# A change to a kernel

A Trainium2 kernel in raw Bass. Each change is traced through the code before it is run; then its result is given, and at the end why.

## The inputs

From the reference program:

~~~python
D_MODEL = 1024
BATCH = 1
SEQ = 256
DEPTH = 2
CHUNK = 64
N_MEM = 256
EPS = 1e-6
MASK_VALUE = -1e30
D_MIX = D_MODEL
HG_HEADS = 4
HG_DIM = D_MIX // 4 // HG_HEADS
D_A = HG_HEADS * HG_DIM
D_B = D_MIX // 4
CONV_W = 3
CONV_GROUPS = 4
D_C = D_MIX - D_A - D_B
MLA_HEADS = 8
MLA_V = D_C // MLA_HEADS
MLA_NOPE = 64
MLA_ROPE = 32
Q_LORA = D_MODEL // 4
KV_LORA = D_MODEL // 8
ROPE_THETA = 10000.0
Q_BLOCK = 128
SPLIT_SIZES = (D_A, D_A, D_A, D_A, D_B, D_B, D_B, Q_LORA, KV_LORA, MLA_ROPE)
D_IN = 4 * D_A + 3 * D_B + Q_LORA + KV_LORA + MLA_ROPE
XA_HEADS = 4
XA_DIM = D_MODEL // XA_HEADS
N_GROUPS = 4
EXPERTS_PER_GROUP = 8
N_EXPERTS = N_GROUPS * EXPERTS_PER_GROUP
TOP_K = 2
D_EXPERT = D_MODEL // 4
kernel_name = 'hybrid_chunk_causal_block'
~~~

The reference program's inputs, by name, type and shape:

~~~text
x: float32 [1, 256, 1024]
mem: float32 [1, 256, 1024]
positions: int32 [1, 256]
norm_mix: float32 [2, 1024]
w_in: float32 [2, 1024, 2208]
hgrn_lower_bounds: float32 [2, 256]
hgrn_norm: float32 [2, 64]
conv_w: float32 [2, 3, 256]
conv_norm: float32 [2, 256]
mla_q_norm: float32 [2, 256]
mla_w_uq: float32 [2, 256, 768]
mla_kv_norm: float32 [2, 128]
mla_w_ukv: float32 [2, 128, 1024]
mla_out_norm: float32 [2, 512]
w_out: float32 [2, 1024, 1024]
norm_cross: float32 [2, 1024]
norm_mem: float32 [2, 1024]
xa_wq: float32 [2, 1024, 1024]
xa_wk: float32 [2, 1024, 1024]
xa_wv: float32 [2, 1024, 1024]
xa_wo: float32 [2, 1024, 1024]
norm_ffn: float32 [2, 1024]
router_group_w: float32 [2, 1024, 4]
router_group_b: float32 [2, 4]
router_expert_w: float32 [2, 4, 1024, 8]
router_expert_b: float32 [2, 4, 8]
expert_w_gate: float32 [2, 32, 1024, 256]
expert_w_up: float32 [2, 32, 1024, 256]
expert_w_down: float32 [2, 32, 256, 1024]
final_norm: float32 [1024]
~~~

## The kernel

This version passes the check below. Parts that the changes do not touch are left out, as marked.

~~~python
from contextlib import ExitStack
import numpy as np
import concourse.bass as bass
from concourse import mybir
F32 = mybir.dt.float32
I32 = mybir.dt.int32
U8 = mybir.dt.uint8
ALU = mybir.AluOpType
ACT = mybir.ActivationFunctionType
AX = mybir.AxisListType
P = 128
L = 2
S = 256
D = 1024
T = S // P
KC = D // P
# ... lines 17 to 20 left out
MH, NOPE, ROPE, MV = 8, 64, 32, 64
# ... lines 22 to 26 left out
NE = NG * EG
FE = 256
SLOTS = 32
QUAD = 4
RING = 6
UNIT = 4096
LEVELS = 5
UNIT_DMAS = 1
LOADED = 16 * UNIT_DMAS
# ... lines 36 to 46 left out
UNIT_NUMBER = {unit[0]: n for n, unit in enumerate(UNITS)}
KEYS_VALUES = [unit[0] for unit in UNITS[:8]]
FIRST_KEYS_VALUES = KEYS_VALUES[:7]
OTHERS = [unit[0] for unit in UNITS[8:]]
# ... lines 51 to 55 left out
UNIT_AT = [0]
for _n in range(len(UNITS)):
    UNIT_AT.append(UNIT_AT[-1] + P * unit_width(_n))
QUADS_PER_STEP = 1
UNITS_PER_QUAD = 6
STEP_UNITS = QUADS_PER_STEP * UNITS_PER_QUAD
DRAIN = 6
EARLY = 6
EARLY_QUAD = 1
EARLY_ORDER = ((0, 1, 3, 2, 4), (0, 1, 5, 3, 2, 4))
assert STEP_UNITS % RING == 0
MOE_STEPS = NE // QUAD // QUADS_PER_STEP
EXPERT_UNITS = NE // QUAD * UNITS_PER_QUAD
QUADS = MOE_STEPS * QUADS_PER_STEP
NEXT_IN_QUAD, NEXT_BEHIND_LAYER = {2: "xk0", 3: "xk1", 4: "xk2", 5: "xk3", 6: "xv0", 7: "xv1"}, ["xv2"]
def units_in_use_order(lay):
    out = []
    for q in range(QUADS):
        ups = {QUADS - 1: 3, DRAIN - 1: 6}.get(q, 4)
        out += [(lay, q * UNITS_PER_QUAD + n) for n in range(ups)]
        if lay == 0 and q in NEXT_IN_QUAD:
            out.append((1, NEXT_IN_QUAD[q]))
        out += [(lay, q * UNITS_PER_QUAD + n) for n in range(ups, 6)]
    return out
def place_units(lay):
    buffers, last_in_ring, last_in_early = {}, [-1] * RING, []
    first_early = (EARLY_QUAD + 1) * UNITS_PER_QUAD - len(EARLY_ORDER[lay])
    for at, unit in enumerate(units_in_use_order(lay)):
        k = unit[1]
        if unit[0] == lay and first_early <= k < (EARLY_QUAD + 1) * UNITS_PER_QUAD:
            buffer = EARLY_ORDER[lay][k - first_early]
        elif unit[0] == lay and last_in_early and last_in_early[0][0] <= last_in_ring[0]:
            buffer = last_in_early.pop(0)[1]
        else:
            buffers[unit] = None
            last_in_ring = last_in_ring[1:] + [at]
            continue
        buffers[unit] = buffer
        if buffer in LOADED_AGAIN[lay]:
            last_in_early.append((at, buffer))
    return buffers
LOADED_AGAIN = ((0, 1, 3, 4), (0, 1, 2, 3, 4, 5))
PLACED = [place_units(lay) for lay in range(L)]
EARLY_USES = [(lay, k, PLACED[lay][lay, k]) for lay in range(L) for k in range(EXPERT_UNITS) if PLACED[lay][lay, k] is not None]
LAST_IN_QUADS = NEXT_IN_QUAD[QUADS - 1]
def early_buffer(lay, k):
    return PLACED[lay][lay, k]
def early_use(lay, k):
# ... lines 104 to 110 stand in the diff
    return max(m for m in range(n) if EARLY_USES[m][2] == EARLY_USES[n][2]) + 1
def units_of_quads(lay, quads):
    return [unit for unit in units_in_use_order(lay) if unit[0] == lay and unit[1] // UNITS_PER_QUAD in quads or unit[0] != lay
            and next(q for q in NEXT_IN_QUAD if NEXT_IN_QUAD[q] == unit[1]) in quads]
def expert_ring_units(lay, quads):
    return [unit for unit in units_of_quads(lay, quads) if PLACED[lay][unit] is None]
RING_ORDER, LATER_ROUNDS_AT = [(0, name) for name in FIRST_KEYS_VALUES + OTHERS], []
for _lay in range(L):
    RING_ORDER += expert_ring_units(_lay, range(DRAIN))
    LATER_ROUNDS_AT.append(len(RING_ORDER))
    RING_ORDER += expert_ring_units(_lay, range(DRAIN, QUADS))
    if _lay == 0:
        RING_ORDER += [(1, name) for name in NEXT_BEHIND_LAYER + OTHERS]
RING_AT = {unit: n for n, unit in enumerate(RING_ORDER)}
# ... lines 125 to 138 left out
def shape_tables():
# ... lines 140 to 152 left out
    half = ROPE // 2
    freq = np.float32(10000.0) ** (-np.arange(half, dtype=np.float32) * np.float32(2.0) / np.float32(ROPE))
    put("invfreq", freq[i % half][:, None])
    sine = i // ROPE % 2 == 1
    put("sinsign", np.where(sine & (i % ROPE < half), -1.0, 1.0)[:, None])
# ... lines 158 to 167 left out
    return t, m.reshape(P, LEVELS * P)
# ... lines 169 to 197 left out
def hybrid_trunk(nc, tables, level_masks, a, out):
    with ExitStack() as ctx:
        def sb(name, shape, dt=F32, stack=ctx):
            return stack.enter_context(nc.sbuf_tensor(name, shape, dt))
        def sem(name):
            return ctx.enter_context(nc.semaphore(name))
        ring = [sb(f"ring{n}", [P, UNIT]) for n in range(RING)]
        early = [None] * EARLY
        early[4] = sb("early4", [P, UNIT])
        early[5] = sb("early5", [P, UNIT])
        h = early[4][:, 0:T * D].rearrange("p (t d) -> p t d", t=T)
        qT = early[4][:, T * D:UNIT].rearrange("p (c s) -> p c s", c=KC)
# ... lines 210 to 237 left out
        with ExitStack() as st:
            for n in (2, 3, 1, 0):
                early[n] = sb(f"early{n}", [P, UNIT], F32, st)
# ... lines 241 to 244 left out
        EARLY_REST = 2 * UNIT
# ... lines 246 to 277 left out
        with ExitStack() as st:
# ... lines 279 to 281 left out
            yy = sb("yy", [P, D], F32, st)
            sel = sb("sel", [P, T, QUAD, SLOTS], F32, st)
            comb = sb("comb", [P, T, QUAD, SLOTS], F32, st)
            hid = sb("hid", [P, FE], F32, st)
            turned = states.rearrange("p a b s -> p (a b) s")
            rt = turned.rearrange("p c s -> p (c s)")
# ... lines 288 to 294 left out
        bank = [ctx.enter_context(nc.psum_tensor(f"bank{n}", [P, 512], F32)) for n in range(8)]
        def sums(t, n):
            return bank[4 + 2 * t + n]
# ... lines 298 to 307 left out
        of_experts = ["rounds", "sel_written", "comb_written", "m_gather", "m_up", "m_turn", "m_down", "m_scatter",
                      "xt_ready", "silu", "hid_ready", "turned", "ya_ready", "yv_ready"]
        EXPERTS = [{n: sem(f"{n}{lay}") for n in of_experts} for lay in range(L)]
        LATER_ROUNDS = [{n: sem(f"later_{n}{lay}") for n in of_experts + ["places_moved"]} for lay in range(L)]
        h_moved = sem("h_moved")
        h_back = sem("h_back")
        next_gained = sem("next_gained")
        unit_in = [sem(f"unit_in{n}") for n in range(RING)]
        early_in = [sem(f"early_in{n}") for n in range(EARLY)]
        unit_free = sem("unit_free")
        early_free = sem("early_free")
        memT_in = [sem(f"memT_in{n}") for n in range(2)]
        first_half_in = sem("first_half_in")
        mem_in = sem("mem_in")
        x_in = sem("x_in")
        xT_in = sem("xT_in")
        tables_in = sem("tables_in")
        params_in = sem("params_in")
        masks_in = sem("masks_in")
        positions_in = sem("positions_in")
        mem_sumsq = sem("mem_sumsq")
# ... lines 329 to 352 left out
        def _(sp):
            issued = sp.alloc_register("issued")
            sp.reg_mov(issued, 0)
            sp.sem_inc(sp_took, 1)
            def expert_unit(lay, k, dst):
                return dst[:, :], expert_units[bass.ds(lay * EXPERT_UNITS + k, 1)].rearrange("u p x -> p (u x)")
            def load_early(lay, n):
                behind = len(EARLY_ORDER[lay]) - EARLY_ORDER[lay].index(n)
                dst, src = expert_unit(lay, (EARLY_QUAD + 1) * UNITS_PER_QUAD - behind, early[n])
                sp.dma_start(dst, src).then_inc(early_in[n], 16)
            def load_half_early(lay, n, half):
                behind = len(EARLY_ORDER[lay]) - EARLY_ORDER[lay].index(n)
                dst, src = expert_unit(lay, (EARLY_QUAD + 1) * UNITS_PER_QUAD - behind, early[n])
                x = slice(half * UNIT // 2, (half + 1) * UNIT // 2)
                sp.dma_start(dst[:, x], src[:, x]).then_inc(early_in[n], 16)
            def static_unit(base, n):
# ... lines 369 to 371 left out
                if before == "xout0":
                    sp.wait_ge(pe_job, INDEX[of, "xo3"] + 1)
                    load_early(of, 2)
                if before == 0:
                    load_half_early(of, 4, 1)
                    sp.wait_ge(M["normed"], in_layer(of, "normed", 6))
                    sp.wait_ge(h_moved, 2 * T * (of + 1))
                    load_half_early(of, 4, 0)
                sp.wait_ge(unit_free, base + (n + 1))
# ... lines 381 to 387 left out
                if isinstance(name, int):
                    dst, src = expert_unit(lay, name, ring[slot])
                else:
                    k = UNIT_NUMBER[name]
                    dst = ring[slot][:, 0:unit_width(k)]
                    src = fixed_units[lay:lay + 1, UNIT_AT[k]:UNIT_AT[k + 1]].rearrange("l (p x) -> p (l x)", p=P)
                sp.dma_start(dst, src).then_inc(unit_in[slot], 16)
            def load_again(lay, k):
# ... lines 396 to 402 stand in the diff
                        static_unit(base, RING_AT[unit])
                    elif unit[1] >= (EARLY_QUAD + 1) * UNITS_PER_QUAD:
                        load_again(lay, unit[1])
            def step_units(base, lay, j):
                for u in range(STEP_UNITS):
                    slot = (LATER_ROUNDS_AT[lay] + u) % RING
                    sp.wait_ge(unit_free, base + (LATER_ROUNDS_AT[lay] + u + 1))
                    dst, src = expert_unit(lay, j * STEP_UNITS + u, ring[slot])
                    sp.dma_start(dst, src).then_inc(unit_in[slot], 16)
            sp.wait_ge(unit_free, 1)
            first = fixed_units[0, UNIT_AT[0]:UNIT_AT[1]].rearrange("(p h x) -> p h x", p=P, h=2)
            for n in range(2):
                half = slice(n * KC // 2 * S, (n + 1) * KC // 2 * S)
                sp.dma_start(memN.rearrange("p c s -> p (c s)")[:, half], a["mem_turned"][:, half]).then_inc(memT_in[n], 16)
                sp.dma_start(ring[0][:, half], first[:, n]).then_inc(first_half_in if n == 0 else unit_in[0], 16)
            static_unit(0, 1)
            sp.dma_start(kT.rearrange("p c s -> p (c s)").rearrange("p (t d) -> p t d", t=T),
                         a["mem"].rearrange("b (t p) d -> p (b t) d", p=P)).then_inc(mem_in, 16)
            sp.dma_start(tab[:, :], tables[:, :]).then_inc(tables_in, 16)
            sp.dma_start(h[:, :, :], a["x"].rearrange("b (t p) d -> p (b t) d", p=P)).then_inc(x_in, 16)
            static_unit(0, 2)
            sp.dma_start(uT.rearrange("p c s -> p (c s)"), a["x_turned"][:, :]).then_inc(xT_in, 16)
            for lay in range(L):
                base = 0 if lay == 0 else sp.snap(issued)
                if lay:
                    quads_units(base, lay - 1, range(DRAIN, QUADS))
# ... lines 429 to 431 left out
                sp.wait_ge(sp_rounds, lay + 1)
                r = sp.value_load(rounds_i[0:1, 0:1], min_val=1, max_val=8)
                sp.sem_inc(sp_took, 1)
                with sp.If(r > 1):
                    with sp.Fori(1, r):
                        with sp.Fori(0, MOE_STEPS) as j2:
                            base_j = sp.snap(issued)
                            step_units(base_j, lay, j2)
                            sp.reg_add(issued, issued, STEP_UNITS)
            base = sp.snap(issued)
            quads_units(base, L - 1, range(DRAIN, QUADS))
            rows_out = out.rearrange("b (t p) d -> p (b t) d", p=P)
            for t in range(T):
                sp.wait_ge(first_scaled, t + 1)
                sp.dma_start(rows_out[:, t, 0:D // 2], result[:, t, 0:D // 2]).then_inc(stored, 16)
                sp.wait_ge(second_scaled, t + 1)
                sp.dma_start(rows_out[:, t, D // 2:D], result[:, t, D // 2:D]).then_inc(stored, 16)
            sp.wait_ge(stored, 16 * 2 * T)
        @block.tensor
        def _(pe):
            ring_base = pe.alloc_register("ring_base")
            pe.reg_mov(ring_base, 0)
            pe.sem_inc(unit_free, RING)
# ... lines 455 to 458 left out
            def begin(name, of=None):
# ... lines 460 to 464 left out
                return bank[JOBS[n][3]]
            def opened(name):
                return bank[JOBS[INDEX[lay, name]][3]]
            def after(name):
                wait_emptied(lay, name)
            def wait_number(base, n):
                pe.wait_ge(unit_in[n % RING], base + LOADED * (n // RING + 1))
            def wait_unit(base, name, of=None):
                wait_number(base, RING_AT[lay if of is None else of, name])
            def transposes(prefix, src, t, halves=(0, 1)):
                pe.wait_ge(M["normed"], in_layer(lay, "normed", {"mix": 0, "cross": 2}[prefix] + t + 1))
                for n in halves:
                    o = begin(f"{prefix}_xt{2 * t + n}")
                    for c in range(4):
                        mm = pe.transpose(o[:, c * P:c * P + P], src[:, t, 4 * n + c], ident)
# ... lines 480 to 491 left out
            def level(lv):
                pe.wait_ge(M["levels_ready"], in_layer(lay, "levels_ready", lv + 1))
                halves = [begin(f"lv{lv}e"), begin(f"lv{lv}o")]
                for t in range(T):
                    for pair in range(2):
                        x = (t * 2 + pair) * P
                        for odd in range(2):
                            lo = CHUNK * odd
                            mm = pe.matmul(halves[odd][:, x:x + P], kl[lo:lo + HD, pair, t * P:t * P + P],
# ... lines 501 to 542 left out
            def free_unit(name, of=None):
                pe.wait_ge(pe_job, INDEX[lay if of is None else of, name] + 1)
                pe.sem_inc(unit_free, 1)
            def unit_memory(base, n, buffer, loads):
                if buffer is None:
                    wait_number(base, n)
                    return ring[n % RING]
                pe.wait_ge(early_in[buffer], LOADED * loads)
                return early[buffer]
            def freed(buffer):
                return unit_free if buffer is None else early_free
            def gather(E, q):
                pe.wait_ge(E["sel_written"], q + 1)
                for half in range(2):
                    for c in range(4):
                        for t in range(T):
                            mm = pe.matmul(bank[half][:, c * P:c * P + P], hn[:, t, half * 4 + c],
                                           sel[:, t].rearrange("p e s -> p (e s)"), start=(t == 0), stop=(t == T - 1))
                    mm.then_inc(E["m_gather"], 1)
            def gather_tile(t, half):
                for c in range(4):
                    mm = pe.matmul(bank[half][:, c * P:c * P + P], hn[:, t, half * 4 + c], sel[:, t].rearrange("p e s -> p (e s)"),
                                   start=(t == 0 and c == 0), stop=(t == T - 1), skip_group_check=(c > 0))
                return mm
            def up(E, q, base, units, free_before, part=range(4)):
                for n in part:
                    number, buffer, loads = units[n]
                    if n % 2 == 0:
                        pe.wait_ge(E["xt_ready"], q * 2 + (n // 2 + 1))
                    w = unit_memory(base, number, buffer, loads).rearrange("p (w e c f) -> p e w c f", e=QUAD, w=2, c=2)
                    for c in range(2):
                        for e in range(QUAD):
                            mm = pe.matmul(bank[2][32 * e:32 * e + 32, :], xT[:, 2 * n + c, 32 * e:32 * e + 32],
                                           w[:, e, :, c], start=(n == 0 and c == 0), stop=(n == 3 and c == 1), tile_position=(0, 32 * e))
                        if n == 0 and c == 0 and free_before is not None:
                            pe.wait_ge(E["m_down"], q * 2)
                            pe.sem_inc(free_before, 1)
                    if n == 3:
                        mm.then_inc(E["m_up"], 1)
                    else:
                        mm.then_inc(freed(buffer), 1)
            def turn(E, q, odd, free_up, behind_job=None):
                pe.wait_ge(E["hid_ready"], q + 1)
                if behind_job is not None:
                    free_unit(behind_job, 1)
                pe.sem_inc(free_up, 1)
                of_hid, of_comb = bank[2][:, 256 - 256 * odd:512 - 256 * odd], bank[2][:, 256 * odd:256 * odd + 256]
                for c in range(2):
                    pe.transpose(of_hid[:, c * P:c * P + P], hid[:, c * P:c * P + P], ident)
                pe.wait_ge(E["comb_written"], q + 1)
# ... lines 593 to 605 stand in the diff
                                           start=(c == 0), stop=(c == 1), tile_position=(0, 32 * e))
                        if n == 0 and c == 0 and behind_job is not None:
                            free_unit(behind_job, 1)
                        if n == 1 and c == 0:
                            pe.wait_ge(E["m_down"], q * 2 + 1)
                            pe.sem_inc(freed(units[0][1]), 1)
                    mm.then_inc(E["m_down"], 1)
            def add_rows(E, q, odd, t, n, last=False):
# ... lines 614 to 619 stand in the diff
            def last_down_and_scatter(E, base, units):
                q = QUADS - 1
# ... lines 622 to 630 stand in the diff
            def spread_rstd(n, diagonals):
                pe.matmul(bank[7][:, n * S:(n + 1) * S], tb("ones"), diagonals, start=True, stop=True).then_inc(rows_turned, 1)
            lay = 0
            o = begin("xk0")
            w = slot_view("xk0")
            for k in range(2):
                for c in range(KC):
                    if k == 0 and c % 2 == 0:
                        pe.wait_ge(mem_gained, c // 2 + 1)
                    if k == 0 and c == 0:
                        pe.wait_ge(first_half_in, LOADED)
# ... lines 642 to 662 left out
            for lay in range(L):
                E = EXPERTS[lay]
# ... lines 665 to 716 left out
                for c in range(KC):
                    rows = slice(2 * ROPE * (c % 2), 2 * ROPE * (c % 2) + 2 * ROPE)
                    mm = pe.matmul(o[rows, 0:S], w[:, c, P:P + 2 * ROPE], uT[:, c], start=(c < 2), stop=(c >= KC - 2),
                                   tile_position=(0, 2 * ROPE * (c % 2)))
# ... lines 721 to 736 left out
                for pair in range(2):
                    for t in range(T):
                        for odd in range(2):
                            hx = (2 * pair + odd) * HD
                            mm = pe.matmul(o[64 * odd:64 * odd + 64, pair * S + t * P:pair * S + t * P + P],
                                           ih[:, t, hx:hx + HD], sacc[:, odd, t, pair], start=True, stop=True)
# ... lines 743 to 826 left out
                for n in range(2):
                    o = begin(f"mo{n}")
                    for t in range(T):
                        for k in range(4):
                            hx = 4 * n + k
                            dst = o[64 * (k % 2):64 * (k % 2) + 64, (k // 2) * S + t * P:(k // 2) * S + (t + 1) * P]
                            for kt in range(t + 1):
                                mm = pe.matmul(dst, mV[:, kt, hx * MV:(hx + 1) * MV], mpt1[:, kt, hx] if t else mpt0[:, hx],
# ... lines 835 to 877 left out
                def outputs(t):
                    after(f"xt{2 * t + 1}")
                    for n in range(2):
                        o = begin(f"xo{2 * t + n}")
                        for k in range(4):
                            ch = 4 * n + k
                            for kt in range(T):
                                mm = pe.matmul(o[:, k * P:(k + 1) * P], vv[:, kt, ch * P:(ch + 1) * P], pT[:, kt, ch // 2, t * P:t * P + P],
                                               start=(k == 0 and kt == 0), stop=(kt == 1), skip_group_check=(k > 0))
# ... lines 887 to 950 left out
                for half in range(2):
                    gather_tile(1, half).then_inc(E["m_gather"], 1)
                def units_of(q, first, behind):
                    ks = [q * UNITS_PER_QUAD + n for n in range(first, behind)]
                    return [(RING_AT.get((lay, k)), early_buffer(lay, k), 0 if early_buffer(lay, k) is None else early_loads(lay, k)) for k in ks]
                def later_rounds(S, r):
                    with pe.If(r > 1):
                        with pe.Fori(MOE_STEPS, r * MOE_STEPS) as step:
                            base_j = pe.snap(ring_base)
                            pe.reg_add(ring_base, ring_base, LOADED * STEP_UNITS // RING)
                            for g in range(QUADS_PER_STEP):
                                q = step * QUADS_PER_STEP + (g - QUADS)
                                at = LATER_ROUNDS_AT[lay] + g * UNITS_PER_QUAD
# ... lines 964 to 966 left out
                                down(S, q, base_j, [(at + n, None, 0) for n in range(4, 6)])
                                pe.wait_ge(S["m_down"], q * 2 + 2)
                                pe.sem_inc(unit_free, 1)
                                for t in range(T):
                                    scatter(S, q, g % 2, t)
                for q in range(QUADS - 1):
                    up(E, q, base, units_of(q, 0, 4), freed(units_of(q - 1, 5, 6)[0][1]) if q and q != DRAIN else None)
# ... lines 974 to 981 left out
                    turn(E, q, q % 2, freed(units_of(q, 3, 4)[0][1]))
# ... lines 983 to 993 left out
                    down(E, q, base, units_of(q, 4, 6), name if q + 1 != DRAIN else None, q + 1 != DRAIN)
                    if q + 1 == DRAIN:
                        for t in range(T):
                            scatter(E, q, q % 2, t)
                        pe.wait_ge(E["m_down"], q * 2 + 2)
                        pe.sem_inc(freed(units_of(q, 5, 6)[0][1]), 1)
# ... lines 1000 to 1006 left out
                q, ups = QUADS - 1, units_of(QUADS - 1, 0, 4)
                up(E, q, base, ups, freed(units_of(q - 1, 5, 6)[0][1]), (0,))
# ... lines 1009 to 1020 left out
                    pe.wait_ge(next_gained, 1)
                    wait_unit(base, name, 1)
                    v1 = begin(name, 1)
                    part_of_values(name, v1, 1, 0, 13)
                up(E, q, base, ups, None, (3,))
                if name is not None:
                    part_of_values(name, v1, 1, 13, 2 * KC).then_inc(pe_job, 1)
                if lay == L - 1:
# ... lines 1029 to 1035 stand in the diff
            steps = [0]
            def tick():
                steps[0] += 1
                return 1
            def settle():
                act.wait_ge(M["act_step"], steps[0])
            def job(name, of=None):
                n = INDEX[lay if of is None else of, name]
                act.wait_ge(pe_job, n + 1)
                return bank[JOBS[n][3]]
            def sum_squares(src, junk, t, ready=None):
                for n in range(2):
                    if ready:
                        act.wait_ge(dve_emptied, emptied(lay, f"{ready}{2 * t + n}"))
                    half = slice(n * D // 2, (n + 1) * D // 2)
                    act.activation(junk[:, half], src[:, t, half], ACT.Square, scale=D ** -0.5,
                                   accum_out=ss[:, 2 * t + n:2 * t + n + 1]).then_inc(M["sumsq"], 1)
            def sum_squares_by_halves(junk, of=None):
                for n in range(2):
# ... lines 1055 to 1061 stand in the diff
                act.wait_ge(M["meansq"], in_layer(lay, "meansq", k + t + 1))
                act.activation(nt[:, t:t + 1], ms[:, t:t + 1], ACT.Ln).then_inc(M["act_step"], tick())
                settle()
                act.activation(rs0[:, t:t + 1], nt[:, t:t + 1], ACT.Exp, scale=-0.5).then_inc(M["rstd0"], 1)
            def last_half_rstd():
                act.wait_ge(M["meansq"], in_layer(lay, "meansq", 6))
                act.wait_ge(M["sumsq"], in_layer(lay, "sumsq", 12))
# ... lines 1069 to 1071 left out
            def copy_out(name, dst, src=None, of=None):
                o = job(name, of)
                act.activation(dst, o[:, :] if src is None else src(o), ACT.Copy).then_inc(act_emptied, 1)
            def keep_memory(of, name):
# ... lines 1076 to 1080 left out
                else:
                    o = job(name, 0)
                    for t in range(T):
                        act.activation(vv[:, t, S * n:S * n + S], o[:, t * S:(t + 1) * S], ACT.Copy,
                                       scale=mem_rs[:, t:t + 1]).then_inc(M["act_step"], tick())
                    settle()
                    act.sem_inc(act_emptied, 1)
            def group_rstd(name, dst, n, done):
                o = job(name)
                act.activation(dst, o[:, :], ACT.Ln, bias=tb("eps"), scale=1.0 / n).then_inc(act_emptied, 1)
                act.wait_ge(act_emptied, emptied(lay, name))
                act.activation(dst, dst, ACT.Exp, scale=-0.5).then_inc(done, 1)
# ... lines 1093 to 1111 left out
            for lay in range(L):
                E = EXPERTS[lay]
                row = slice(lay, lay + 1)
# ... lines 1115 to 1124 left out
                else:
                    for t in range(T):
                        act.wait_ge(M["normed"], in_layer(lay, "normed", t + 1))
                        for n in range(2):
                            act.activation(h[:, t, 512 * n:512 * n + 512], sums(t, n)[:, :], ACT.Copy).then_inc(h_back, 1)
# ... lines 1130 to 1157 left out
                act.activation(lat[:, 2], o[:, 0:S], ACT.Copy).then_inc(act_emptied, 1)
# ... lines 1159 to 1174 left out
                for n in range(2):
                    o = job(f"mk{n}")
                    for odd in range(2):
                        rows = slice(NOPE * odd, NOPE * odd + NOPE)
                        i = act.activation(mkT[rows, 4 * n + odd:4 * n + odd + 3:2], o[rows, :].rearrange("p (c s) -> p c s", c=2), ACT.Copy)
                        i.then_inc(M["act_step"], tick())
                    settle()
                    act.sem_inc(act_emptied, 1)
# ... lines 1183 to 1213 left out
                def exponentials(t):
                    for n in range(2 * t, 2 * t + 2):
# ... lines 1216 to 1223 left out
                        act.sem_inc(act_emptied, 1)
# ... lines 1225 to 1233 left out
                def start_sums(t, n):
                    act.wait_ge(dve_emptied, emptied(lay, f"xout{2 * t + n}"))
                    act.wait_ge(dve_emptied, emptied(lay, ("xo2", "xo3", "xout1", "xout2")[2 * t + n]))
                    act.activation(sums(t, n)[:, :], h[:, t, 512 * n:512 * n + 512], ACT.Copy).then_inc(h_moved, 1)
                for t in range(T):
# ... lines 1239 to 1246 left out
                    act.activation(hn[:, t].rearrange("p c k -> p (c k)"), h[:, t], ACT.Copy, scale=rs[:, t:t + 1]).then_inc(M["normed"], 1)
# ... lines 1248 to 1251 left out
                load_tables(SILU_TABLES)
                def gates(E, q):
                    act.wait_ge(E["m_up"], q + 1)
                    act.activation(hid[:, :], bank[2][:, 0:FE], ACT.Silu).then_inc(E["silu"], 1)
                def keep_turns(E, q, odd):
                    act.wait_ge(E["m_turn"], q + 1)
                    act.activation(turned[:, 2 * odd:2 * odd + 4].rearrange("p c s -> p (c s)"), bank[2][:, :], ACT.Copy).then_inc(E["turned"], 1)
# ... lines 1259 to 1267 stand in the diff
                    with act.If(r > 1):
                        with act.Fori(MOE_STEPS, r * MOE_STEPS) as step:
                            for g in range(QUADS_PER_STEP):
                                q = step * QUADS_PER_STEP + (g - QUADS)
                                gates(S, q)
                                keep_turns(S, q, g % 2)
                                first_outputs(S, q)
                for q in range(QUADS):
                    gates(E, q)
                    keep_turns(E, q, q % 2)
                    if lay == 0 and q in NEXT_IN_QUAD and q + 1 != DRAIN:
                        keep_memory(1, NEXT_IN_QUAD[q])
                    if q + 1 == QUADS:
# ... lines 1281 to 1287 stand in the diff
                        later_rounds(LATER_ROUNDS[lay])
            sum_squares_by_halves(hn.rearrange("p t c k -> p t (c k)"), L - 1)
            act.wait_ge(M["meansq"], in_layer(L, "meansq", 1))
            act.activation(nt[:, :], ms[:, :], ACT.Ln).then_inc(M["act_step"], tick())
            settle()
            act.activation(rs0[:, :], nt[:, :], ACT.Exp, scale=-0.5).then_inc(M["rstd0"], 1)
            act.wait_ge(last_rstd, 1)
            for t in range(T):
                act.activation(result[:, t, 0:D // 2], result[:, t, 0:D // 2], ACT.Copy, scale=rs[:, t:t + 1]).then_inc(first_scaled, 1)
        @block.vector
        def _(dve):
# ... lines 1299 to 1306 left out
            def job(name):
                n = INDEX[lay, name]
                dve.wait_ge(pe_job, n + 1)
                return bank[JOBS[n][3]]
# ... lines 1311 to 1318 left out
            def refine(k, t):
                col = slice(t, t + 1)
# ... lines 1321 to 1326 left out
            def norm_tile(dst, k, t):
                refine(k, t)
                dve.tensor_scalar(dst.rearrange("p (c k) -> p c k", c=KC), h[:, t].rearrange("p (k c) -> p c k", c=KC),
                                  rs[:, t:t + 1], None, ALU.mult).then_inc(M["normed"], 1)
            def keep_transposes(prefix, gain, t, halves=(0, 1)):
                for n in halves:
# ... lines 1333 to 1360 left out
            dve.sem_inc(lb_x, 1)
# ... lines 1362 to 1395 left out
            dve.tensor_copy(mem_rows, bank[7][:, 0:S]).then_inc(setup_done, 1)
# ... lines 1397 to 1403 left out
            for lay in range(L):
                E = EXPERTS[lay]
# ... lines 1406 to 1411 left out
                if lay == 0:
# ... lines 1413 to 1421 left out
                    for c in range(KC):
                        dve.scalar_tensor_tensor(uT[:, c], uT[:, c], gains[:, 0, c:c + 1], bank[7][:, S:2 * S], ALU.mult, ALU.mult).then_inc(x_ready, 1)
                else:
                    for t in range(T):
                        refine(0, t)
                        for n in range(2):
                            i = dve.tensor_scalar(nrow[:, t].rearrange("p (c k) -> p c k", c=KC)[:, :, 64 * n:64 * n + 64],
                                                  sums(t, n).rearrange("p (k c) -> p c k", c=KC), rs[:, t:t + 1], None, ALU.mult)
# ... lines 1430 to 1474 left out
                def keep_level(lv):
                    for odd in range(2):
                        o = job(f"lv{lv}{'eo'[odd]}")
                        gone(dve.copy_predicated(sacc[:, odd].rearrange("p t c s -> p (t c) s"),
# ... lines 1479 to 1500 left out
                dve.sem_inc(M["qk_state"], 1)
                keep_level(4)
                dve.wait_ge(dve_emptied, emptied(lay, "lv4o"))
                dve.sem_inc(M["scores_done"], 1)
# ... lines 1505 to 1509 left out
                dve.sem_inc(M["ktok_scaled"], 1)
# ... lines 1511 to 1523 left out
                for odd in range(2):
                    rows = slice(2 * ROPE * odd, 2 * ROPE * odd + 2 * ROPE)
                    st(dve.tensor_tensor(kpr[rows, :], o[rows, 0:S], ropeT[rows, 1 - odd], ALU.mult))
                settle()
                dve.sem_inc(dve_emptied, 1)
                dve.wait_ge(dve_emptied, emptied(lay, "kp"))
                dve.sem_inc(M["kp_turned"], 1)
# ... lines 1531 to 1535 left out
                dve.sem_inc(M["lat_ready"], 1)
                o0, o1 = job("u0"), job("u1")
                def diag(x, pair, odd):
                    return x[64 * odd:64 * odd + 64, pair * P + 64 * odd:pair * P + 64 * odd + 64]
                for odd in range(2):
                    for pair in range(2):
                        lo = slice(64 * odd, 64 * odd + 64)
                        st(dve.tensor_copy(states[lo, 0, pair, lo], diag(o0, pair, odd)))
                for ch, (o, off) in ((1, (o1, 0)), (2, (o0, 2))):
                    settle()
                    for odd in range(2):
                        for pair in range(2):
                            lo = slice(64 * odd, 64 * odd + 64)
                            st(dve.scalar_tensor_tensor(states[lo, ch, pair, lo], states[lo, ch - 1, pair, lo],
                                                        small[lo, 48 + 4 * pair + ch:49 + 4 * pair + ch], diag(o, pair + off, odd), ALU.mult, ALU.add))
                settle()
                dve.sem_inc(dve_emptied, 2)
                dve.sem_inc(M["state_ready"], 1)
                o = job("ksum")
                for odd in range(2):
                    rows = slice(NOPE * (1 - odd), NOPE * (1 - odd) + NOPE)
                    st(dve.tensor_copy(mkT[rows, odd::2], o[rows, 0:S].unsqueeze(1).broadcast_to([NOPE, MH // 2, S])))
                settle()
                dve.sem_inc(dve_emptied, 1)
                dve.sem_inc(M["mla_k"], 1)
# ... lines 1561 to 1565 left out
                dve.sem_inc(M["mixed"], 1)
# ... lines 1567 to 1576 left out
                dve.sem_inc(M["o_sum"], 1)
# ... lines 1578 to 1582 left out
                dve.sem_inc(M["mla_q"], 1)
# ... lines 1584 to 1586 left out
                dve.sem_inc(M["mixed"], 1)
                for t, mp in enumerate((mp0, mp1)):
                    keys = P * (t + 1)
                    per = 4 if t == 0 else 2
                    for n in range(2 if t == 0 else 4):
                        o = job(f"ms{n if t == 0 else 2 + n}")[:, :].rearrange("p (k s) -> p k s", k=per)
                        dst = mp[:, n * per:(n + 1) * per]
                        st(dve.tensor_scalar(dst[:, :, 0:keys - 64], o[:, :, 0:keys - 64], QK ** -0.5, None, ALU.mult))
                        dve.wait_ge(M["dve_step"], steps[0])
                        gone(dve.tensor_scalar(dst[:, :, keys - 64:keys], o[:, :, keys - 64:keys], QK ** -0.5, tb("chunkmask"), ALU.mult, ALU.add))
# ... lines 1597 to 1610 left out
                dve.sem_inc(M["mixed"], 1)
# ... lines 1612 to 1642 left out
                dve.sem_inc(M["ffn_rstd"], 1)
# ... lines 1644 to 1659 left out
                def first_largest(x, top, t, n, equal):
                    col = slice(t, t + 1)
# ... lines 1662 to 1667 left out
                def choose(t):
                    col = slice(t, t + 1)
# ... lines 1670 to 1685 left out
                    dve.sem_inc(M["r_chosen"], 1)
# ... lines 1687 to 1692 left out
                def first_slots(t, written):
                    dve.tensor_tensor(sel[:, t], place[:, t, 0:QUAD].unsqueeze(2).broadcast_to([P, QUAD, SLOTS]),
                                      tb("low_numbers")[:, NE - SLOTS:NE].unsqueeze(1).broadcast_to([P, QUAD, SLOTS]), ALU.is_equal).then_inc(written, 1)
# ... lines 1696 to 1708 left out
                dve.sem_inc(M["ffn_rstd"], 1)
# ... lines 1710 to 1712 left out
                ne = QUADS_PER_STEP * QUAD
                def slot_matrix(E, q, places, e):
                    dve.tensor_tensor(sel[:, :], places[:, :, e].unsqueeze(3).broadcast_to([P, T, QUAD, SLOTS]),
                                      tb("low_numbers")[:, NE - SLOTS:NE].unsqueeze(1).unsqueeze(1).broadcast_to([P, T, QUAD, SLOTS]),
                                      ALU.is_equal).then_inc(E["sel_written"], 1)
                def weighted_slots(E, q, e):
                    dve.wait_ge(E["sel_written"], q + 1)
                    dve.tensor_tensor(comb[:, :], sel[:, :], combine[:, :, e].unsqueeze(3).broadcast_to([P, T, QUAD, SLOTS]),
                                      ALU.mult).then_inc(E["comb_written"], 1)
                def experts(q):
                    return slice(q * QUAD, (q + 1) * QUAD)
                def keep_inputs(E, q):
                    for half in range(2):
                        dve.wait_ge(E["m_gather"], q * 2 + (half + 1))
                        dve.tensor_tensor(xT[:, 4 * half:4 * half + 4], bank[half][:, :].rearrange("p (c s) -> p c s", c=4),
                                          gains[:, 3, 4 * half:4 * half + 4].unsqueeze(2).broadcast_to([P, 4, P]), ALU.mult).then_inc(E["xt_ready"], 1)
                def hidden(E, q):
                    dve.wait_ge(E["silu"], q + 1)
                    dve.tensor_tensor(hid[:, :], hid[:, :], bank[2][:, FE:2 * FE], ALU.mult).then_inc(E["hid_ready"], 1)
                def second_outputs(E, q):
                    dve.wait_ge(E["m_down"], q * 2 + 2)
                    dve.tensor_copy(yy[:, 512:1024], bank[1][:, :]).then_inc(E["yv_ready"], 1)
# ... lines 1735 to 1738 left out
                dve.sem_inc(M["r_exp"], 2)
# ... lines 1740 to 1760 left out
                def later_rounds(S):
                    r = dve.value_load(rounds_i[0:1, 0:1], min_val=1, max_val=8)
                    with dve.If(r > 1):
                        dve.tensor_copy(later_place[:, :, :], place[:, :, :]).then_inc(S["places_moved"], 1)
                        with dve.Fori(MOE_STEPS, r * MOE_STEPS) as step:
# ... lines 1766 to 1771 left out
                            for g in range(QUADS_PER_STEP):
                                q = step * QUADS_PER_STEP + (g - QUADS)
                                e = bass.ds(first + g * QUAD, QUAD)
# ... lines 1775 to 1778 left out
                                second_outputs(S, q)
                dve.wait_ge(E["comb_written"], 1)
                slot_matrix(E, 1, place, experts(1))
                def count_rounds():
# ... lines 1783 to 1792 left out
                    dve.sem_inc(sp_rounds, 1)
                for q in range(QUADS):
# ... lines 1795 to 1797 left out
                    if q + 1 not in (DRAIN, QUADS):
# ... lines 1799 to 1801 left out
                    if q + 2 not in (DRAIN, DRAIN + 1, QUADS, QUADS + 1):
                        dve.wait_ge(E["comb_written"], q + 2)
                        slot_matrix(E, q + 2, place, experts(q + 2))
                    if q + 1 != QUADS:
                        second_outputs(E, q)
# ... lines 1807 to 1814 left out
            for t in range(T):
                dve.wait_ge(M["sumsq"], in_layer(L, "sumsq", t + 1))
                st(dve.tensor_tensor(result[:, t, 0:D // 2], sums(t, 0)[:, :], last_gain[0], ALU.mult))
# ... lines 1818 to 1823 left out
            for t in range(T):
                col = slice(t, t + 1)
# ... lines 1826 to 1829 left out
            dve.sem_inc(last_rstd, 1)
            for t in range(T):
                dve.scalar_tensor_tensor(result[:, t, D // 2:D], sums(t, 1)[:, :], rs[:, t:t + 1], last_gain[1], ALU.mult, ALU.mult).then_inc(second_scaled, 1)
        @block.gpsimd
        def _(pool):
# ... lines 1835 to 1847 left out
            pool.sem_inc(angles, 1)
# ... lines 1849 to 1852 left out
def reduced_angles(engine, step, dst, positions, angle, turns, part_of, frequency, quarter, halfpi):
# ... lines 1854 to 1858 left out
    src = angle
    for part in (6.28125, 0.0019340515136718750, 2 * np.pi - 6.28125 - 0.0019340515136718750):
        step(engine.tensor_scalar(part_of, turns, -float(part), None, ALU.mult))
        step(engine.tensor_tensor(dst, part_of, src, ALU.add))
        src = dst
    step(engine.tensor_scalar(dst, dst, halfpi, 3.1415925, ALU.add, ALU.min))
    step(engine.tensor_scalar(dst, dst, -3.1415925, None, ALU.max))
def pack_turned(x):
    return x.reshape(S, P, KC).transpose(1, 2, 0).reshape(P, KC * S)
def pack_params(a):
    def chunks(x, n):
        return x.reshape(L, n, P).transpose(2, 0, 1)
    parts = [a[n].reshape(L, P, KC).transpose(1, 0, 2) for n in ("norm_mix", "norm_cross", "norm_mem")]
    parts.append(chunks(a["norm_ffn"], KC))
    parts.append(np.concatenate([a["hgrn_norm"]] * (P // HD), axis=1).reshape(L, P, 1).transpose(1, 0, 2))
    parts += [chunks(a["conv_norm"], 2), chunks(a["mla_q_norm"], 2), chunks(a["mla_kv_norm"], 1), chunks(a["mla_out_norm"], 4)]
    parts.append(a["conv_w"].reshape(L, 3, 2, P).transpose(3, 0, 1, 2).reshape(P, L, 6))
    parts.append(chunks(a["hgrn_lower_bounds"], 2))
    return np.concatenate(parts, axis=2)
def pack_router(a):
    w = np.concatenate([a["router_group_w"], a["router_expert_w"].transpose(0, 2, 1, 3).reshape(L, D, NE)], axis=2)
    b = np.concatenate([a["router_group_b"], a["router_expert_b"].reshape(L, NE)], axis=1)
    return w.reshape(L, KC, P, NG + NE).transpose(0, 2, 1, 3).reshape(L, P, KC * (NG + NE)), b
def pack_fixed_units(a):
    half = ROPE // 2
    swapped = lambda x: np.concatenate([x[..., half:], x[..., :half]], axis=-1)
# ... lines 1885 to 1887 left out
    q = a["mla_w_uq"].reshape(L, -1, MH // 2, 2, QK)
    nope, pe = q[..., :NOPE], q[..., NOPE:]
    even = np.concatenate([nope, pe, swapped(pe)], axis=-1)[:, :, :, 0]
    odd = np.concatenate([pe, swapped(pe), nope], axis=-1)[:, :, :, 1]
    a["mla_w_uq"] = np.stack([even, odd], axis=3).reshape(L, -1, MH * QROWS)
    kv = a["mla_w_ukv"].reshape(L, -1, MH, NOPE + MV)
    a["mla_w_ukv"] = np.concatenate([kv[..., :NOPE].reshape(L, -1, MH * NOPE), kv[..., NOPE:].reshape(L, -1, MH * MV)], axis=2)
    out = np.empty((L, UNIT_AT[-1]), np.float32)
    for n, (name, w, n0, n1, rows) in enumerate(UNITS):
        x = a[w][:, :, n0:n1]
        rows_in = x.shape[1]
        if rows == "(p c)":
            x = x.reshape(L, P, rows_in // P, n1 - n0)
        else:
            x = x.reshape(L, rows_in // P, P, n1 - n0).transpose(0, 2, 1, 3)
        out[:, UNIT_AT[n]:UNIT_AT[n + 1]] = x.reshape(L, -1)
    return out
def pack_expert_units(a):
    nq = NE // QUAD
    out = np.empty((L, nq, UNITS_PER_QUAD, P, UNIT), np.float32)
# ... lines 1908 to 1914 stand in the diff
_PACKED = ["w_in", "mla_w_uq", "mla_w_ukv", "w_out", "xa_wq", "xa_wk", "xa_wv", "xa_wo",
           "expert_w_gate", "expert_w_up", "expert_w_down"]
def kernel(**inputs):
    import numpy as _np
    import concourse.bacc as _bacc
    from concourse import mybir as _mybir
    from concourse.bass_utils import run_bass_kernel_spmd as _run
# ... lines 1922 to 1941 left out
~~~

## The check

Each version is built for the chip and then run in the instruction-level simulator with its race detector on. The run must end, and the outputs must be finite and agree with the reference within bounds. A version can fail by a data race, a semaphore race, a deadlock, NaN or inf, wrong values, a read of memory that it has not written, or a refusal by the build. The simulator fills memory that was never written with NaN and refuses most reads of bytes that still belong to an earlier tile.

## Change 1, to the kernel above

~~~diff
--- before.py
+++ after.py
@@ -104,7 +104,7 @@
     return next(n for n, use in enumerate(EARLY_USES) if use[:2] == (lay, k))
 def early_loads(lay, k):
     n = early_use(lay, k)
-    by_halves = [use[2] == 4 and use[1] < (EARLY_QUAD + 1) * UNITS_PER_QUAD for use in EARLY_USES]
+    by_halves = [use[2] == 4 and use[1] < (EARLY_QUAD + 1) * UNITS_PER_QUAD or use[1] == EXPERT_UNITS - 1 for use in EARLY_USES]
     return sum(1 + by_halves[m] for m in range(n + 1) if EARLY_USES[m][2] == EARLY_USES[n][2])
 def early_freed_by(lay, k):
     n = early_use(lay, k)
@@ -396,7 +396,12 @@
                 n = early_buffer(lay, k)
                 sp.wait_ge(early_free, early_freed_by(lay, k))
                 dst, src = expert_unit(lay, k, early[n])
-                sp.dma_start(dst, src).then_inc(early_in[n], 16)
+                if k == EXPERT_UNITS - 1:
+                    for half in range(2):
+                        x = slice(half * UNIT // 2, (half + 1) * UNIT // 2)
+                        sp.dma_start(dst[:, x], src[:, x]).then_inc(early_in[n], 16)
+                else:
+                    sp.dma_start(dst, src).then_inc(early_in[n], 16)
             def quads_units(base, lay, quads):
                 for unit in units_of_quads(lay, quads):
                     if PLACED[lay][unit] is None:
@@ -593,13 +598,15 @@
                 for t in range(T):
                     mm = pe.transpose(of_comb[:, t * P:t * P + P], comb[:, t].rearrange("p e s -> p (e s)"), ident)
                 mm.then_inc(E["m_turn"], 1)
+            def down_view(unit):
+                return unit.rearrange("p (h e c x) -> p e c h x", h=2, e=QUAD, c=2)
             def down(E, q, base, units, behind_job=None, next_gathered=False, halves=(0, 1)):
                 pe.wait_ge(E["turned"], q + 1)
                 for n in halves:
                     number, buffer, loads = units[n]
                     if next_gathered:
                         pe.wait_ge(E["xt_ready"], (q + 1) * 2 + (n + 1))
-                    w = unit_memory(base, number, buffer, loads).rearrange("p (e c x) -> p e c x", e=QUAD, c=2)
+                    w = down_view(unit_memory(base, number, buffer, loads))
                     for c in range(2):
                         for e in range(QUAD):
                             mm = pe.matmul(bank[n][32 * e:32 * e + 32, :], turned[:, 2 + c, 32 * e:32 * e + 32], w[:, e, c],
@@ -614,6 +621,25 @@
                 pe.wait_ge(E["ya_ready"] if n == 0 else E["yv_ready"], q + 1)
                 pe.matmul(sums(t, n)[:, :], turned[:, 4 * odd + t], yy[:, n * 512:n * 512 + 512],
                           start=False, stop=last, skip_group_check=True).then_inc(E["m_scatter"], 1)
+            def last_quarter(E, units, n):
+                q = QUADS - 1
+                number, buffer, loads = units[1]
+                w = down_view(unit_memory(None, number, buffer, loads - 1 + n))
+                x = slice(n * S, n * S + S)
+                for c in range(2):
+                    for e in range(QUAD):
+                        mm = pe.matmul(bank[1][32 * e:32 * e + 32, x], turned[:, 2 + c, 32 * e:32 * e + 32], w[:, e, c, n],
+                                       start=(c == 0), stop=(c == 1), tile_position=(0, 32 * e))
+                    if n == 0 and c == 0:
+                        pe.wait_ge(E["m_down"], q * 2 + 1)
+                        pe.sem_inc(freed(units[0][1]), 1)
+                mm.then_inc(E["m_down"], 1)
+            def add_last_quarter(E, odd, t, n):
+                q = QUADS - 1
+                pe.wait_ge(E["yv_ready"], q + n + 1)
+                x = slice(n * S, n * S + S)
+                pe.matmul(sums(t, 1)[:, x], turned[:, 4 * odd + t], yy[:, 512 + n * S:512 + n * S + S],
+                          start=False, stop=True, skip_group_check=True).then_inc(E["m_scatter"], 1)
             def scatter(E, q, odd, t):
                 for n in range(2):
                     add_rows(E, q, odd, t, n)
@@ -622,9 +648,11 @@
                 down(E, q, base, units, halves=(0,))
                 add_rows(E, q, q % 2, 0, 0, True)
                 add_rows(E, q, q % 2, 1, 0, True)
-                down(E, q, base, units, halves=(1,))
-                add_rows(E, q, q % 2, 0, 1, True)
-                add_rows(E, q, q % 2, 1, 1, True)
+                last_quarter(E, units, 0)
+                last_quarter(E, units, 1)
+                for n in range(2):
+                    for t in range(T):
+                        add_last_quarter(E, q % 2, t, n)
             def keep_busy(into, n):
                 for _ in range(n):
                     pe.matmul(bank[into][:, 0:P], ident, tb("before"), start=True, stop=True)
@@ -1029,7 +1057,7 @@
                     keep_busy(3, 3)
                 turn(E, q, q % 2, freed(ups[3][1]), name)
                 last_down_and_scatter(E, base, units_of(q, 4, 6))
-                pe.wait_ge(E["m_down"], q * 2 + 2)
+                pe.wait_ge(E["m_down"], q * 2 + 3)
                 pe.sem_inc(freed(units_of(q, 5, 6)[0][1]), 1)
         @block.scalar
         def _(act):
@@ -1055,7 +1083,7 @@
                     half = slice(n * D // 2, (n + 1) * D // 2)
                     for t in range(T):
                         if of is not None:
-                            act.wait_ge(EXPERTS[of]["m_scatter"], 4 * (QUADS - 1) + (2 * n + t + 1))
+                            act.wait_ge(EXPERTS[of]["m_scatter"], 4 * (QUADS - 1) + (4 * n + t + 1))
                         act.activation(junk[:, t, half], h[:, t, half] if of is None else sums(t, n)[:, :], ACT.Square, scale=D ** -0.5,
                                        accum_out=ss[:, 2 * t + n:2 * t + n + 1]).then_inc(M["sumsq"], 1)
             def first_rstd(k, t):
@@ -1259,9 +1287,12 @@
                 def first_outputs(E, q):
                     act.wait_ge(E["m_down"], q * 2 + 1)
                     act.activation(yy[:, 0:512], bank[0][:, :], ACT.Copy).then_inc(E["ya_ready"], 1)
-                def second_outputs(E, q):
-                    act.wait_ge(E["m_down"], q * 2 + 2)
-                    act.activation(yy[:, 512:1024], bank[1][:, :], ACT.Copy).then_inc(E["yv_ready"], 1)
+                def last_outputs(E):
+                    q = QUADS - 1
+                    for n in range(2):
+                        x = slice(n * S, n * S + S)
+                        act.wait_ge(E["m_down"], q * 2 + n + 2)
+                        act.activation(yy[:, 512 + n * S:512 + n * S + S], bank[1][:, x], ACT.Copy).then_inc(E["yv_ready"], 1)
                 def later_rounds(S):
                     act.wait_ge(E["rounds"], 1)
                     r = act.value_load(rounds_i[0:1, 0:1], min_val=1, max_val=8)
@@ -1281,7 +1312,7 @@
                         load_tables(LN_EXP_TABLES)
                     first_outputs(E, q)
                     if q + 1 == QUADS:
-                        second_outputs(E, q)
+                        last_outputs(E)
                     if q + 1 == DRAIN:
                         if lay == 0:
                             keep_memory(1, NEXT_IN_QUAD[q])
@@ -1908,7 +1939,7 @@
     for k, name in enumerate(("expert_w_gate", "expert_w_up")):
         x = a[name].reshape(L, nq, QUAD, 4, 2, P, FE).transpose(0, 1, 3, 5, 2, 4, 6).reshape(L, nq, 4, P, QUAD, 2 * FE)
         out.reshape(L, nq, UNITS_PER_QUAD, P, 2, QUAD, 2 * FE)[:, :, 0:4, :, k] = x
-    x = a["expert_w_down"].reshape(L, nq, QUAD, 2, P, 2, 512).transpose(0, 1, 5, 4, 2, 3, 6)
+    x = a["expert_w_down"].reshape(L, nq, QUAD, 2, P, 2, 2, S).transpose(0, 1, 5, 4, 6, 2, 3, 7)
     out[:, :, 4:6] = x.reshape(L, nq, 2, P, UNIT)
     return out.reshape(L * EXPERT_UNITS, P, UNIT)
 _INS = ["x", "mem", "positions", "final_norm"]
~~~

### Trace

1. Hunks in order.
- `early_loads`: unit 47 counts as two loads of its early buffer.
- `load_again`: unit 47 arrives as two DMAs, both incrementing `early_in[n]`.
- `down_view`: new layout (h e c x) for down units.
- `last_quarter` and `add_last_quarter`: `bank[1]`, `sums(t, 1)`, `m_down`, `yv_ready` and `m_scatter` in 256-column pieces.
- `last_down_and_scatter`: calls them in place of the second half.
- PE's final wait moves to `q * 2 + 3`.
- `sum_squares_by_halves`: `2 * n` becomes `4 * n`.
- `last_outputs`: two copies out of `bank[1]` replace one.
- `pack_expert_units`: the down weights are permuted to match.

2. Is unit 47 always in an early buffer? `last_quarter` passes `None` as base, which would fail for a ring unit. In layer 0, units 7..11 take buffers 0,1,3,2,4. The placement then gives buffer 4 to units 20, 29 and 38. At position 51 the oldest ring position is 44 and the early list is (40,1),(41,3),(42,4),(48,0), so units 45, 46, 47 take buffers 1, 3, 4. In layer 1 the groups of six alternate: 6..11, 18..23, 30..35 and 42..47 are early in order 0,1,5,3,2,4. Unit 47 is in buffer 4 both times, so the base is never used.

3. Count of loads for buffer 4 in layer 0: unit 11 gives 2, units 20, 29 and 38 give 3, unit 47 gives 2, hence 7. In layer 1: 7, then unit 11 by halves 9, units 23 and 35 make 11, unit 47 makes 13. `and` binds before `or`, so the flag is right. Total increments agree with full waits of 112 and 208. `early_freed_by` counts uses, which do not change.

4. Layout. Host: 1024 columns split into n, h, x with S = 256; the transpose gives (L, nq, n, P, h, e, c, x). The view `"p (h e c x) -> p e c h x"` inverts it: h = 0 is bytes 0..8191 of the row, h = 1 the rest, matching the DMA halves `0:2048` and `2048:4096`. In `down`, `w[:, e, c]` is [P, 2, 256] against 512 output columns, the shape form `up` already feeds with `w[:, e, :, c]`. The later rounds go through `down` and get the same view. Values are consistent.

5. Does the first quarter wait only for its own half? `w = down_view(unit_memory(None, number, buffer, loads - 1 + n))` leads to `pe.wait_ge(early_in[buffer], LOADED * loads)`. In layer 0, n = 0 waits for 16 * 6 = 96 and n = 1 for 112. SP issues both halves back to back after one `early_free` wait, with nothing between them. Before them the semaphore stands at 80. Both DMAs span 128 partitions and spread over 16 engines, each posting +1. The Trainium skill's page "DMA: Bandwidth & Descriptors" says two DMAs in flight sharing one semaphore can satisfy an intermediate wait before the first has landed, and asks for one semaphore per in-flight slot. So 96 may be, for example, 12 increments from half 0 and 4 from half 1. Nothing orders the 32 increments against the wait of 96.

6. Does another wait cover it? The other waits there, among them `turned` at 8 and, later, `m_down` at 15, do not concern the two loads of unit 47. The older halves of buffer 4 (`load_half_early`) are also two increments, but their consumer waits only for their sum, 2 loads. The startup halves use `memT_in[n]`, `first_half_in` and `unit_in[0]`, separate semaphores. The new wait alone stops midway. Layer 1 repeats it: 176 before, 192 for n = 0, 208 for n = 1. The semaphore race is present.

7. `bank[1]` between PE and ACT. `last_quarter(.., 0)` brings `m_down` to 16. ACT waits `q * 2 + n + 2` = 16 and reads `bank[1][:, 0:256]`. PE goes directly to `last_quarter(.., 1)`, writing `bank[1][32e:32e+32, 256:512]`, guarded only by `early_in` at 112. The columns are disjoint but bank and quadrants are the same. The PSUM page of the Trainium skill states that a TensorE write and a ScalarE read there collide even at disjoint columns. Nothing makes PE wait for `yv_ready` before that write, so a bank conflict is a second fault, after the wait of step 5 in PE's program.

8. The accumulation bits: quarter 1's `start=(c == 0)` clears bits of the bank, but quarter 0 is already finished and no matmul adds to it again. Its data stay.

9. Counts. `m_down` reaches 14 after seven quads, then 15 for half 0, 16 and 17. PE frees at `q * 2 + 3` = 17. `yv_ready` goes 7 to 8 to 9; the adds wait 8 and 9. `m_scatter` stands at 28, first halves give 29 and 30, quarters 31, 32 (n = 0), 33, 34 (n = 1). ACT waits 28 + 4n + t + 1: 29, 30, 33, 34. Each is the last write of that sums bank. The counts close.

10. ACT writes `yy[:, 768:1024]` while PE reads `yy[:, 512:768]`: disjoint SBUF bytes. Old reads of `yy` by quad 6 precede on PE, ahead of its increment of `m_down` for quad 7. That closes. Readers of `m_scatter` in left-out lines are not judged.

11. Weighing: values and totals hold. Two faults stand: the intermediate wait on `early_in[4]`, ambiguous on every schedule, and the same-bank write and read. The wait comes first in PE's order and in layer 0. The forecast is a semaphore race there, with the bank conflict as the next candidate.

Verdict before the run: it fails with a semaphore race (chance of passing: 6 in 100).

### Result

The version failed with a semaphore race.

~~~text
SemaphoreRace: PE (I-2624) waits for semaphore $218 early_in4 >= 96, which can be met by SP (I-321) (incremented it to 96) and also by SP (I-322) (incremented it to 112): on hardware the wait may pass after either.
~~~

## Trying a fix

Step 5 found this: the two SP DMAs of unit 47 raise `early_in4` to 96 and 112, and PE waits for 96 between them. The second half needs another semaphore; `first_half_in` is idle by then. Step 7's `bank[1]` overlap is mended through `bank[2]`, already emptied by `turned`.

~~~diff
--- before.py
+++ after.py
@@ -105,5 +105,5 @@
 def early_loads(lay, k):
     n = early_use(lay, k)
-    by_halves = [use[2] == 4 and use[1] < (EARLY_QUAD + 1) * UNITS_PER_QUAD or use[1] == EXPERT_UNITS - 1 for use in EARLY_USES]
+    by_halves = [use[2] == 4 and use[1] < (EARLY_QUAD + 1) * UNITS_PER_QUAD for use in EARLY_USES]
     return sum(1 + by_halves[m] for m in range(n + 1) if EARLY_USES[m][2] == EARLY_USES[n][2])
 def early_freed_by(lay, k):
@@ -400,5 +400,5 @@
                     for half in range(2):
                         x = slice(half * UNIT // 2, (half + 1) * UNIT // 2)
-                        sp.dma_start(dst[:, x], src[:, x]).then_inc(early_in[n], 16)
+                        sp.dma_start(dst[:, x], src[:, x]).then_inc(early_in[n] if half == 0 else first_half_in, 16)
                 else:
                     sp.dma_start(dst, src).then_inc(early_in[n], 16)
@@ -625,9 +625,11 @@
                 q = QUADS - 1
                 number, buffer, loads = units[1]
-                w = down_view(unit_memory(None, number, buffer, loads - 1 + n))
+                if n == 1:
+                    pe.wait_ge(first_half_in, LOADED * (lay + 2))
+                w = down_view(unit_memory(None, number, buffer, loads))
                 x = slice(n * S, n * S + S)
                 for c in range(2):
                     for e in range(QUAD):
-                        mm = pe.matmul(bank[1][32 * e:32 * e + 32, x], turned[:, 2 + c, 32 * e:32 * e + 32], w[:, e, c, n],
+                            mm = pe.matmul(bank[1 + n][32 * e:32 * e + 32, x], turned[:, 2 + c, 32 * e:32 * e + 32], w[:, e, c, n],
                                        start=(c == 0), stop=(c == 1), tile_position=(0, 32 * e))
                     if n == 0 and c == 0:
@@ -1293,5 +1295,5 @@
                         x = slice(n * S, n * S + S)
                         act.wait_ge(E["m_down"], q * 2 + n + 2)
-                        act.activation(yy[:, 512 + n * S:512 + n * S + S], bank[1][:, x], ACT.Copy).then_inc(E["yv_ready"], 1)
+                        act.activation(yy[:, 512 + n * S:512 + n * S + S], bank[1 + n][:, x], ACT.Copy).then_inc(E["yv_ready"], 1)
                 def later_rounds(S):
                     act.wait_ge(E["rounds"], 1)
~~~

Each half now has its own count: `early_in4` stands at 96 and 176 for the first halves, `first_half_in` at 32 and 48 for the second, and every older increment was awaited before. `bank[2]` is free after `turned`, and PE waits for its copy through `yv_ready` before reusing it. No semaphore is added. The risk lies in left-out lines: another reader of `first_half_in`, of `m_scatter`, or a job that holds `bank[2]`. Chance of passing: 84 in 100.

The patched version passed the check.

The simulator reported no race and the outputs agreed with the reference; no chip ran it. The patch cures the fault and keeps both halves in flight. It gives up nothing of the change, though `first_half_in` now serves two purposes. That it is idle by then, and that no job holds `bank[2]`, rests partly on left-out lines. The `bank[2]` hunk was never tested alone, so the passing run does not prove it was needed.

## Why change 1 failed

The deciding rule is in the Trainium skill's page "DMA: Bandwidth & Descriptors", as well as in the message. Each of up to 16 engines posts its own +1, so an intermediate count under two DMAs in flight does not say which bytes have landed. A chip could read stale weights. Before the change unit 47 was one DMA, and the halves of unit 11 were awaited only by their sum.

The trace in hindsight. The forecast was right, and step 5 decided it. The result settles the ambiguity of the wait. It does not settle step 7's bank conflict, which no run reported; the patched version lacks it, because the second quarter goes to `bank[2]` while ScalarE reads `bank[1]`. Step 10 left the readers of `m_scatter` in the left-out lines unjudged; the patched version keeps the same `m_scatter` counts and passed, so they did not break it.

To carry over. When one load is split into two DMAs that are in flight together, check that no consumer waits for a count between their increments on a shared semaphore; and when an output bank is consumed by pieces, check that the writer of the next piece waits for the reader of the last, or writes to another bank or to other quadrants of the same bank.
